# A change to a kernel

A Trainium2 kernel in raw Bass. Each change is traced through the code before it is run; then its result is given, and at the end why.

## The inputs

From the reference program:

~~~python
D_MODEL = 1024
BATCH = 1
SEQ = 256
DEPTH = 2
DEC_BATCH = 8
DEC_SEQ = 8
PAST_LEN = 2048
PAGE_SIZE = 128
PLE_DIM = 256
W_POOL = 512
POOL_WINDOWS = (2, 4, 8, 16)
N_POOL_GROUPS = 4
POOL_GROUP = W_POOL // N_POOL_GROUPS
POOL_BUF = max(POOL_WINDOWS) - 1
W_SCONV = 512
SCONV_K = 3
W_CCONV = 512
CCONV_K = 31
D_FF = 2816
N_BRANCH = 3
IN_COLS = W_POOL + 3 * W_SCONV + 2 * W_CCONV + N_BRANCH * D_MODEL
EPS = 1e-6
kernel_name = "hybrid_pool_shortconv_conformer_decoder_step"
~~~

The reference program's inputs, by name, type and shape:

~~~text
x_prompt: float32 [1, 256, 1024]
x_sample: float32 [8, 8, 1024]
p_prompt: float32 [2, 1, 256, 256]
p_sample: float32 [2, 8, 8, 256]
state_pool: float32 [2, 8, 15, 512]
state_sconv: float32 [2, 8, 2, 512]
state_cconv: float32 [2, 8, 30, 512]
g_f1_pre: float32 [2, 1024]
w_f1_gate: float32 [2, 1024, 2816]
w_f1_up: float32 [2, 1024, 2816]
w_f1_down: float32 [2, 2816, 1024]
g_f1_post: float32 [2, 1024]
g_mix_pre: float32 [2, 1024]
w_in: float32 [2, 1024, 6144]
pool_w: float32 [2, 4, 128, 128]
pool_scale: float32 [2, 512]
w_pool_out: float32 [2, 512, 1024]
sc_conv: float32 [2, 3, 512]
w_sc_out: float32 [2, 512, 1024]
cf_conv: float32 [2, 31, 512]
cf_conv_b: float32 [2, 512]
cf_ln_g: float32 [2, 512]
cf_ln_b: float32 [2, 512]
w_cf_out: float32 [2, 512, 1024]
w_o: float32 [2, 1024, 1024]
g_mix_post: float32 [2, 1024]
g_f2_pre: float32 [2, 1024]
w_f2_gate: float32 [2, 1024, 2816]
w_f2_up: float32 [2, 1024, 2816]
w_f2_down: float32 [2, 2816, 1024]
g_f2_post: float32 [2, 1024]
g_ple_pre: float32 [2, 1024]
w_ple_gate: float32 [2, 1024, 1024]
w_ple_proj: float32 [2, 256, 1024]
g_ple_post: float32 [2, 1024]
g_final: float32 [1024]
~~~

## The kernel

This version passes the check below. Parts that the changes do not touch are left out, as marked.

~~~python
from contextlib import ExitStack
import concourse.bass as bass
from concourse import mybir
F32 = mybir.dt.float32
F32R = mybir.dt.float32r
ALU = mybir.AluOpType
ACT = mybir.ActivationFunctionType
P = 128
DEPTH = 2
D = 1024
DFF = 2816
W = 512
PLE = 256
SEQ, NSEQ, SLEN = 256, 8, 8
T = SEQ + NSEQ * SLEN
TPAD = 384
DT, FT, WT, PT = D // P, DFF // P, W // P, PLE // P
EPS = 1e-6
CK, SK, WMAX = 31, 3, 16
CH, SH, AH = CK - 1, SK - 1, WMAX - 1
# ... lines 21 to 57 left out
RING3 = 4
_COLS = [("g_f1_post", DT), ("g_mix_pre", DT), ("g_mix_post", DT), ("g_f2_pre", DT), ("g_f2_post", DT),
         ("g_ple_pre", DT), ("g_ple_post", DT), ("g_next", DT), ("pool_scale", WT), ("cf_conv_b", WT),
         ("cf_ln_g", WT), ("cf_ln_b", WT), ("sc_conv", SK * WT), ("cf_conv", CK * WT)]
COL = {n: sum(k for _, k in _COLS[:i]) for i, (n, _) in enumerate(_COLS)}
NCOL = sum(k for _, k in _COLS)
FIRST_G = DEPTH * NCOL
# ... lines 65 to 68 left out
def trunk(nc, x, par, side, early, w_proj, streams, y, states):
    with ExitStack() as ctx:
        def sb(name, cols, dt=F32, where=ctx):
            return where.enter_context(nc.sbuf_tensor(name, [P, *cols], dt))
        def sem(name):
            return ctx.enter_context(nc.semaphore(name))
# ... lines 75 to 83 left out
        sg = sb("sg", [RING3, T])
        sq = sb("sq", [2, T])
        ssq = sb("ssq", [TPAD])
        rb = sb("rb", [T])
        pars = sb("pars", [NPAR])
        cur = sb("cur", [NCOL])
        ones = sb("ones", [P])
# ... lines 91 to 102 left out
            mid_hi = sb("mid_hi", [FT, T], F32R, ffn)
            mid_lo = sb("mid_lo", [FT, T], F32R, ffn)
        cbuf = sb("cbuf", [WT, padded(CH)])
        sbuf = sb("sbuf", [WT, padded(SH)])
        abuf = sb("abuf", [WT, padded(AH)])
        bg = sb("bg", [WT, T])
        cc = sb("cc", [WT, T])
# ... lines 110 to 116 left out
        ps = ctx.enter_context(nc.psum_tensor("ps", [P, 8, 512], F32))
        STATB = 7
        bc = ps[:, STATB, 64:64 + T]
        FIRST_BANKS = (4, 5, 6, 3)
# ... lines 121 to 137 left out
        squared = sem("squared")
        f_out = sem("f_out")
        summed = sem("summed")
# ... lines 141 to 146 left out
        step_t = sem("step_t")
        h_ready = sem("h_ready")
# ... lines 149 to 194 left out
        def v_moved(L, ph, n):
            return L * NMOVED + MOVED0[ph] + n + 5
        def v_sq(L, name, m):
            return L * NSQ + (m + 1 if name is None else DT + SQ0[name] + m + 1)
# ... lines 199 to 218 left out
        def part(i, buf, hist_rows, tile, at):
            row = buf[:, tile, :]
            return pad_sample(row, hist_rows, at) if i else pad_prompt(row, hist_rows, at)
# ... lines 222 to 228 stand in the diff
            def load_x(c):
                k = slice(c * (DT // 2), (c + 1) * (DT // 2))
                sp.dma_start(h[:, k, :], x.rearrange("p (k t) -> p k t", t=T)[:, k, :]).then_inc((loaded, loaded_rest)[c], 16)
            load_x(0)
            def load_pair(L, ph, pair, layer=None):
                src = streams[ph]
                for s in range(2):
                    sp.wait_ge(w_lo, L * NHALF + 4 * (PAIR0[ph] + pair) + 2 * s + 2)
                    row = ((L if layer is None else layer) * PAIRS[ph] + pair) * 2 + s
                    sp.dma_start(raw[:, 2 * s:2 * s + 2, 0:HALF[ph]],
                                 src[bass.ds(row, 1), :, :].rearrange("a p (h n) -> (a p) h n", h=2)
                                 ).then_inc(raw_in[s], 16)
            load_pair(0, "f1_up", 0)
            load_x(1)
            with sp.Fori(0, DEPTH) as L:
# ... lines 244 to 247 left out
                for ph, n, _ in PHASES:
# ... lines 249 to 252 left out
                    if ph == "f2_dn":
                        sp.wait_ge(moved, v_moved(L, "out2", DT - 1))
                        sp.dma_start(proj_raw, w_proj[bass.ds(L, 1), :, :].rearrange("a p n -> (a p) n")).then_inc(proj_in, 16)
                    if n > 2:
                        with sp.Fori(1 if ph == "f1_up" else 0, n) as i:
# ... lines 258 to 261 left out
                load_pair(L + 1, "f1_up", 0, layer=DEPTH - 1)
        @block.tensor
        def _(pe):
# ... lines 265 to 272 left out
            def pair_of_x(L, ph, pair, moved0, between={}, stat=None, banks_free=False, xl=None):
                for j in range(4):
                    wait_half(L, ph, pair, j)
                    if j < 3 and banks_free:
                        pass
                    else:
                        pe.wait_ge(moved, moved0 + j - 4)
                    for k in range(DT):
                        if xl is not None and j == 0:
                            pe.wait_ge(x_ready, xl + k + 1)
                        mm = products(ps[:, j, 0:T], j, k * P, x_hi[:, k, :], x_lo[:, k, :], k == 0, k == DT - 1)
                    mm.then_inc(halves_done, 1)
                    if j in between:
                        between[j](L, stat)
            def first_pair(L, ph, xl, stat):
                half = DT // 2
                def some(j, ks):
                    for k in ks:
                        mm = products(ps[:, FIRST_BANKS[j], 0:T], j, k * P, x_hi[:, k, :], x_lo[:, k, :], k == 0, k == DT - 1)
                    return mm
                for j in range(3):
                    wait_half(L, ph, 0, j)
                for k in range(half):
                    pe.wait_ge(x_ready, xl + k + 1)
                    for j in range(3):
                        some(j, [k])
                wait_half(L, ph, 0, 3)
                if ph == "pg":
                    pe.wait_ge(proj_act, (L + 1) * (DT - PROJ_DVE))
                some(3, range(half))
                for k in range(half, DT):
                    pe.wait_ge(x_ready, xl + k + 1)
                    for j in range(2):
                        mm = some(j, [k])
# ... lines 307 to 325 stand in the diff
                for t in range(3):
                    n = min(P, T - t * P)
                    mm = pe.matmul(ps[:, STATB, 64 + t * P:64 + t * P + n], rinv[:, t:t + 1].broadcast_to([P, P]),
                                   ident[:, 0:n], start=True, stop=True)
                mm.then_inc(bc_full, 1)
            def down(L, ph, banks_left, which, n):
                with pe.Fori(0, PAIRS[ph]) as i:
                    pe.wait_ge(moved, banks_left)
                    for j in range(4):
                        g, c = j % 2, j // 2
                        wait_half(L, ph, i, j)
                        if c == 0:
                            pe.wait_ge(f_out, v_f(L, n, 2 * i + g - 2))
                        pe.wait_ge(mid_ready, L * 2 * FT + which * FT + 2 + (c + 1) * (FT // 2))
                        for k in range(FT // 2):
                            m = c * (FT // 2) + k
                            mm = products(ps[:, g, 0:T], j, k * P, mid_hi[:, m, :], mid_lo[:, m, :], m == 0, m == FT - 1)
                        mm.then_inc(halves_done, 1)
            def narrow(L, ph, kt, rhs_hi, rhs_lo):
                for j in range(4):
                    wait_half(L, ph, 0, j)
                    for c in range(2):
                        q = 2 * j + c
                        pe.wait_ge(moved, v_moved(L, ph, q) - 4)
                        for k in range(kt):
                            mm = products(ps[:, q % 4, 0:T], j, k * 2 * P + c * P, rhs_hi[:, k, :], rhs_lo[:, k, :],
                                          k == 0, k == kt - 1)
                    mm.then_inc(halves_done, 1)
# ... lines 354 to 360 stand in the diff
                keep_warm(WARM_SUM)
                sums(L, "post1")
# ... lines 363 to 369 stand in the diff
                pe.wait_ge(yb_ready, L * WT + WT)
                narrow(L, "out0", WT, y0_hi, y0_lo)
                pair_of_x(L, "gate1", 0, v_moved(L, "gate1", 0))
                def pool_products(L, _):
                    pe.wait_ge(pw_split, L * 2 + 4)
                    for g in range(WT):
                        pe.wait_ge(pm_ready, L * WT + g + 1)
                        if g == 3:
                            pe.wait_ge(moved, v_moved(L, "gate1", 4))
                        out = ps[:, POOLW_BANKS[g], 0:T]
# ... lines 380 to 383 left out
                pair_of_x(L, "gate1", 1, v_moved(L, "gate1", 4), {1: pool_products})
                pe.wait_ge(moved, v_moved(L, "poolw", WT - 1))
# ... lines 386 to 388 left out
                pair_of_x(L, "gate2", 0, v_moved(L, "gate2", 0), {2: sums, 3: spread}, "ln")
                pair_of_x(L, "gate2", 1, v_moved(L, "gate2", 4))
# ... lines 391 to 393 left out
                pair_of_x(L, "wo", 0, v_moved(L, "out2", 8), xl=v_x(L, "m", -1))
                for j in range(4):
                    wait_half(L, "wo", 1, j)
                    pe.wait_ge(f_out, v_f(L, 1, j))
                    for k in range(DT):
                        mm = products(ps[:, j, 0:T], j, k * P, x_hi[:, k, :], x_lo[:, k, :], k == 0, k == DT - 1)
                    mm.then_inc(halves_done, 1)
                keep_warm(WARM_SUM)
                sums(L, "post2")
# ... lines 403 to 409 stand in the diff
                def project(q):
                    if q == 5:
                        pe.wait_ge(f_out, v_f(L, 2, DT - 1))
                    if q == DT - 1:
                        pe.wait_ge(proj_act, L * (DT - PROJ_DVE) + 1)
                    for k in range(PT):
                        c = (2 * PT * (q // 2) + 2 * k + q % 2) * P
                        ph, pl = p_hi[:, k * T:(k + 1) * T], p_lo[:, k * T:(k + 1) * T]
                        out = ps[:, PROJ_BANKS[q], 0:T]
                        pe.matmul(out, proj_hi[:, c:c + P], ph, start=k == 0, stop=False)
                        pe.matmul(out, proj_hi[:, c:c + P], pl, start=False, stop=False)
                        mm = pe.matmul(out, proj_lo[:, c:c + P], ph, start=False, stop=k == PT - 1)
                    mm.then_inc(proj_done, 1)
# ... lines 423 to 425 left out
                sums(L, "post3")
                project(2)
                spread(L, "post3")
                for q in range(3, DT):
# ... lines 430 to 436 stand in the diff
                keep_warm(WARM_X)
            sums(DEPTH, None)
            spread(DEPTH, None)
        @block.scalar
        def _(act):
            def split(L, ph, pair, j):
                if j % 2 == 0:
                    act.wait_ge(raw_in[j // 2], (L * NPAIR + PAIR0[ph] + pair + 1) * 16)
                act.wait_ge(halves_done, v_half(L, ph, pair, j))
                n = HALF[ph]
                act.activation(w_hi_sb[:, j, 0:n], raw[:, j, 0:n], ACT.Copy).then_inc(w_hi, 1)
            def square(src, L, name, m, par):
                act.wait_ge(summed, v_sq(L, name, m - 2))
                act.activation(sq[:, par, :], src, ACT.Square).then_inc(squared, 1)
            def finish_root(L, name):
                act.wait_ge(stat_full, v_stat(L, name))
                twice = 4.0 if name in ("post1", "post3") else 1.0
                width = W if name == "ln" else D
                e = eps[:, 1:2] if twice == 4.0 else eps[:, 0:1]
                act.activation(root[:, :], ps[:, STATB, 0:3], ACT.Sqrt, bias=e, scale=twice / width).then_inc(root_ready, 1)
            def keep_rb(L, name):
                act.wait_ge(bc_full, v_stat(L, name))
                act.activation(rb[:, :], bc, ACT.Copy).then_inc(rb_ready, 1)
            def output(src, L, name, m, par, gain):
                square(src, L, name, m, par)
                act.activation(f[:, bass.ds(m, 1), :] if not isinstance(m, int) else f[:, m, :], src, ACT.Copy,
                               scale=cur[:, bass.ds(COL[gain] + m, 1)] if not isinstance(m, int)
                               else cur[:, COL[gain] + m:COL[gain] + m + 1]).then_inc(f_out, 1)
            def last_output(src, L, name, m, par, gain, nxt):
                square(src, L, name, m, par)
# ... lines 467 to 478 stand in the diff
            def chase(L, n, pre, gain):
                if n == 2:
                    keep_product(L, 3)
                    keep_product(L, 4)
                for m in range(1, DT + 1):
                    if m < DT:
                        act.wait_ge(h_ready, L * 4 * DT + n * DT + m + 1)
                        if n == 2:
                            act.wait_ge(proj_done, x_over_proj(L, m))
                        act.activation(x_hi[:, m, :], h[:, m, :], ACT.Copy,
# ... lines 489 to 504 stand in the diff
                act.activation(out, src, ACT.Sigmoid).then_inc(sig, 1)
            def up_step(L, ph, nxt, pair, prev_pair, split_from=0):
                for j in range(4):
                    if j >= split_from:
                        split(L, nxt, pair, j)
                    if j % 2 == 1:
                        sigmoid(sg[:, j // 2, :], ga[:, j // 2, :], L, ph, 4 * prev_pair + j - 1)
            def down_step(L, ph, nxt, pair, prev_pair, name, gain, last=False):
                for j in range(4):
                    if j >= 2:
                        act.wait_ge(halves_done, v_half(L, ph, prev_pair, j) + 4)
                        if j == 3 and last:
                            last_output(ps[:, 1, 0:T], L, name, DT - 1, 1, gain, (L, nxt, pair))
                            break
# ... lines 519 to 525 stand in the diff
                    act.activation(pw_hi[:, :], pw_raw, ACT.Copy).then_inc(pw_hi_ready, 1)
                with act.Fori(2, PAIRS[up]) as i:
                    up_step(L, up, up, i, i - 1)
                up_step(L, up, dn, 0, PAIRS[up] - 1)
                if up == "f2_up":
                    act.wait_ge(proj_in, L * 16 + 16)
                    act.wait_ge(halves_done, v_half(L, up, PAIRS[up] - 1, 3) + 4)
                    act.activation(proj_hi, proj_raw, ACT.Copy).then_inc(proj_hi_ready, 1)
                act.preload_act_table(ACT.Sqrt)
                with act.Fori(1, PAIRS[dn]) as i:
                    down_step(L, dn, dn, i, i - 1, name, gain)
                down_step(L, dn, after, 0, PAIRS[dn] - 1, name, gain, last=True)
            tap_of_3 = iter(range(1, CK))
            def product3(L):
# ... lines 540 to 545 left out
                if k > RING3:
                    act.wait_ge(tap3, L * (CK - 1) + k - RING3)
                c = COL["cf_conv"] + k * WT + 3
                for i in range(2):
                    op = act.activation(tok(i, sg[:, k % RING3, :]), part(i, cbuf, CH, 3, k), ACT.Copy, scale=cur[:, c:c + 1])
                op.then_inc(prod3, 1)
            def gates(L, ph, group, name, m0, nxt, pair):
                for j in range(4):
                    split(L, nxt, pair, j)
# ... lines 555 to 558 left out
            for m in range(DT):
                if m == 0:
                    act.wait_ge(loaded, 32)
                if m == DT // 2:
                    for j in range(4):
                        split(0, "f1_up", 0, j)
                    act.wait_ge(loaded_rest, 16)
                act.activation(x_hi[:, m, :], h[:, m, :], ACT.Copy,
                               scale=pars[:, FIRST_G + m:FIRST_G + m + 1]).then_inc(xhi_ready, 1)
                if m >= 2:
                    act.wait_ge(summed, m - 1)
                act.activation(sq[:, m % 2, :], h[:, m, :], ACT.Square).then_inc(squared, 1)
            with act.Fori(0, DEPTH) as L:
                keep_norm(L, None, "f1_up")
                act.wait_ge(par_ready, L + 1)
                ffn(L, "f1_up", "f1_dn", "glu", "post1", "g_f1_post")
                chase(L, 0, "pre1", "g_mix_pre")
                keep_norm(L, "pre1", "glu")
# ... lines 577 to 583 stand in the diff
                            act.activation(sg[:, j // 2, :], gb[:, j // 2, :], ACT.Sigmoid).then_inc(sig, 1)
                for nxt in (("short", 1), ("pool", 0), ("bgate", 0), ("gate0", 0)):
                    for j in range(4):
                        split(L, *nxt, j)
# ... lines 588 to 600 left out
                for j in range(4):
                    split(L, "out1", 0, j)
                    sigmoid(gate[:, 4 + j, :], ga[:, j % 2, :], L, *(("gate1", 4 + j) if j < 2 else ("gate1b", j - 2)))
                    if j == 1:
                        for g in range(WT):
                            act.wait_ge(poolw_done, L * WT + g + 1)
                            act.activation(y0_hi[:, g, :], ps[:, POOLW_BANKS[g], 0:T], ACT.Copy,
                                           scale=cur[:, COL["pool_scale"] + g:COL["pool_scale"] + g + 1]).then_inc(ya_hi, 1)
                for j in range(4):
                    split(L, "gate2", 0, j)
                for j in range(4):
                    split(L, "gate2", 1, j)
                    if j < 2:
                        for t in (2 * j, 2 * j + 1):
                            act.wait_ge(ln_step, L * 3 * WT + t + 1)
                            square(cc[:, t, :], L, "ln", t, t % 2)
# ... lines 617 to 621 left out
                for t in range(WT):
                    act.wait_ge(ln_step, L * 3 * WT + WT + t + 1)
                    act.activation(sg[:, t, :], cc[:, t, :], ACT.Sigmoid,
                                   scale=cur[:, COL["cf_ln_g"] + t:COL["cf_ln_g"] + t + 1],
                                   bias=cur[:, COL["cf_ln_b"] + t:COL["cf_ln_b"] + t + 1]).then_inc(ln_sig, 1)
                for j in range(4):
                    split(L, "out2", 0, j)
                    sigmoid(gate[:, 4 + j, :], ga[:, j % 2, :], L, "gate2", 4 + j)
                    if j < 2:
                        for t in (j, j + 2):
                            act.wait_ge((silu_even, silu_odd)[j], L * 2 + t // 2 + 1)
                            act.activation(y1_hi[:, t, :], cc[:, t, :], ACT.Copy).then_inc(yc_hi, 1)
                for j in range(4):
                    if j < 3:
                        split(L, "wo", 0, j)
                    for m in (2 * j, 2 * j + 1):
                        act.wait_ge(added, L * 2 * DT + DT + m + 1)
                        act.activation(x_hi[:, m, :], f[:, m, :], ACT.Copy).then_inc(xhi_ready, 1)
                act.preload_act_table(ACT.Sqrt)
                split(L, "wo", 0, 3)
                for pair, nxt in ((0, ("wo", 1)), (1, ("f2_up", 0))):
                    for j in range(4):
                        act.wait_ge(halves_done, v_half(L, "wo", pair, j) + 4)
                        if pair == 1 and j == 3:
                            last_output(ps[:, 3, 0:T], L, "post2", DT - 1, 1, "g_mix_post", (L, "f2_up", 0))
                            break
                        output(ps[:, j, 0:T], L, "post2", 4 * pair + j, j % 2, "g_mix_post")
                        split(L, *nxt, j)
                chase(L, 1, "pre2", "g_f2_pre")
                keep_norm(L, "pre2", "f2_up")
                act.wait_ge(staged, L * 6 + 6)
                act.dma_start(states[bass.ds(L, 1), :, :].rearrange("a p n -> (a p) n"), hist[:, :]).then_inc(stored, 16)
                ffn(L, "f2_up", "f2_dn", "pg", "post3", "g_f2_post")
                chase(L, 2, "pre3", "g_ple_pre")
# ... lines 656 to 662 stand in the diff
                    sigmoid(sg[:, m % RING3, :], ga[:, m % 2, :], L, "pg", m)
                    if m:
                        act.wait_ge(ple_out, L * DT + m)
                        output(gate[:, m - 1, :], L, "post4", m - 1, (m - 1) % 2, "g_ple_post")
                    if pair == 1 and j < 2:
                        split(L + 1, "f1_up", 0, j)
                act.wait_ge(ple_out, L * DT + DT)
                last_output(gate[:, DT - 1, :], L, "post4", DT - 1, 1, "g_ple_post", (L + 1, "f1_up", 0))
# ... lines 671 to 679 left out
        def _(dve):
            def split(L, ph, pair, j):
                dve.wait_ge(w_hi, v_half(L, ph, pair, j))
                n = HALF[ph]
                dve.tensor_tensor(w_lo_sb[:, j, 0:n], raw[:, j, 0:n], w_hi_sb[:, j, 0:n].bitcast(F32),
                                  ALU.subtract).then_inc(w_lo, 1)
            def add_square(L, name, m, par, src=None):
# ... lines 687 to 712 stand in the diff
                    else:
                        dve.wait_ge(xhi_ready, v_xhi(L, b, m))
                    dve.scalar_tensor_tensor(x_lo[:, m, :], h[:, m, :], cur[:, g + m:g + m + 1],
                                             x_hi[:, m, :].bitcast(F32), ALU.mult, ALU.subtract).then_inc(x_ready, 1)
# ... lines 717 to 719 left out
                invert(L, post)
                if n == 2:
                    keep_product(L, 2)
# ... lines 723 to 753 stand in the diff
            def up_step(L, ph, which, nxt, pair, prev_pair, banks, split_from=0):
                for j in range(4):
                    g = j // 2
                    dve.wait_ge(halves_done, v_half(L, ph, prev_pair, j) + 4)
                    if j % 2 == 0:
                        dve.wait_ge(mid_ready, L * 2 * FT + which * FT + 2 * prev_pair + g + 1)
                    move((ga, gb)[j % 2][:, g, :], banks[j])
                    if j >= split_from:
# ... lines 762 to 773 stand in the diff
                    dve.tensor_tensor(pw_lo[:, :], pw_raw, pw_hi[:, :].bitcast(F32), ALU.subtract).then_inc(pw_split, 1)
                with dve.Fori(2, PAIRS[up]) as i:
                    up_step(L, up, which, up, i, i - 1, range(4))
                up_step(L, up, which, dn, 0, PAIRS[up] - 1, range(4))
                if up == "f2_up":
# ... lines 779 to 783 left out
                down_step(L, after, 0, PAIRS[dn] - 1, name, last=True)
            def gate_step(L, ph, group, pair, nxt, sname, m0, banks=range(4), taps=(), short=False):
                for j in range(4):
# ... lines 787 to 789 left out
                    split(L, *nxt, j)
# ... lines 791 to 795 left out
            def long_taps(L, n):
                for _ in range(n):
                    k, t = next(todo)
                    c = COL["cf_conv"] + k * WT + t
                    if k == 0:
                        dve.wait_ge(glu_ready, L * WT + t + 1)
                    for i in range(2):
                        src, dst = part(i, cbuf, CH, t, k), tok(i, cc[:, t, :])
                        if k == 0:
                            b = COL["cf_conv_b"] + t
                            dve.tensor_scalar(dst, src, cur[:, c:c + 1], cur[:, b:b + 1], ALU.mult, ALU.add).then_inc(tap, 1)
                        else:
                            dve.wait_ge(tap, L * NTAP + 2 * TAP_AT[k - 1, t] + i + 1)
                            dve.scalar_tensor_tensor(dst, src, cur[:, c:c + 1], dst, ALU.mult, ALU.add).then_inc(tap, 1)
            NC3 = (2 * SK + 1) * WT
            def short_conv(L, t):
                dve.wait_ge(cv_ready, L * WT + t + 1)
                for k in range(SK):
                    c = COL["sc_conv"] + k * WT + t
                    for i in range(2):
                        src, dst = part(i, sbuf, SH, t, k), tok(i, f[:, t, :])
                        if k == 0:
                            dve.tensor_scalar(dst, src, cur[:, c:c + 1], None, ALU.mult).then_inc(c3, 1)
                        else:
                            dve.wait_ge(c3, L * NC3 + 2 * SK * t + 2 * (k - 1) + i + 1)
                            dve.scalar_tensor_tensor(dst, src, cur[:, c:c + 1], dst, ALU.mult, ALU.add).then_inc(c3, 1)
            def short_gate(L, t):
                dve.wait_ge(c3, L * NC3 + 2 * SK * (t + 1))
                dve.wait_ge(moved, v_moved(L, "bgate", t))
                dve.tensor_tensor(f[:, t, :], f[:, t, :], bg[:, t, :], ALU.mult).then_inc(c3, 1)
            dve.memset(ssq[:, T:TPAD], 0.0).then_inc(w_lo, 4)
            dve.memset(ones[:, :], 1.0).then_inc(moved, 4)
# ... lines 828 to 830 left out
            for m in range(DT):
                if m == 0:
                    dve.wait_ge(loaded, 32)
                if m == DT // 2:
                    for j in range(4):
                        split(0, "f1_up", 0, j)
# ... lines 837 to 840 left out
                add_square(0, None, m, m % 2)
            with dve.Fori(0, DEPTH) as L:
                dve.wait_ge(x_ready, L * NX + DT)
                dve.tensor_copy(cur[:, :], pars[:, bass.ds(L * NCOL, NCOL)]).then_inc(par_ready, 1)
                dve.wait_ge(par_ready, L + 1)
                keep_norm(L, 0, None, "f1_up")
                ffn(L, "f1_up", "f1_dn", "glu", 0, "post1")
                boundary(L, 0, "b1", "post1", "pre1", "g_mix_pre", (L, "glu", 0))
                keep_norm(L, 1, "pre1", "glu")
                for n, (ph, pair, nxt) in enumerate([("glu", 0, ("glu", 1)), ("glu", 1, ("short", 0)),
                                                     ("short", 0, ("short", 1)), ("short", 1, ("pool", 0))]):
                    for j in range(4):
                        dve.wait_ge(halves_done, v_half(L, ph, pair, j) + 4)
# ... lines 854 to 860 stand in the diff
                dve.wait_ge(hist_in, L * 6 + 6)
                for j in range(4):
                    dve.wait_ge(halves_done, v_half(L, "pool", 0, j) + 4)
                    dve.tensor_tensor(part(0, abuf, AH, j, AH), prompt(ps[:, j, 0:T]), prompt(rb), ALU.mult)
                    dve.tensor_tensor(part(1, abuf, AH, j, AH), sample(ps[:, j, 0:T]), sample(rb), ALU.mult).then_inc(moved, 1)
                    split(L, "bgate", 0, j)
                    long_taps(L, 3)
                for j in range(4):
                    dve.wait_ge(halves_done, v_half(L, "bgate", 0, j) + 4)
                    move(bg[:, j, :], j)
# ... lines 871 to 876 left out
                for j in range(4):
                    dve.wait_ge(halves_done, v_half(L, "out0", 0, j) + 4)
                    for m in (2 * j, 2 * j + 1):
                        dve.wait_ge(sig, v_sig(L, "gate0", m))
                        dve.tensor_tensor(f[:, m, :], ps[:, m % 4, 0:T], gate[:, m, :], ALU.mult).then_inc(moved, 1)
# ... lines 882 to 884 left out
                for j in range(4):
# ... lines 886 to 889 left out
                    if j == 1:
                        for g in range(WT):
                            dve.wait_ge(ya_hi, L * WT + g + 1)
                            c = COL["pool_scale"] + g
# ... lines 894 to 896 left out
                def add_branch(b, nxt, xlo):
                    for j in range(4):
# ... lines 899 to 902 left out
                        for m in (2 * j, 2 * j + 1):
# ... lines 904 to 907 left out
                            dve.tensor_tensor(gb[:, m % 2, :], ps[:, m % 4, 0:T], gate[:, m, :], ALU.mult).then_inc(moved, 1)
# ... lines 909 to 917 left out
                for t in range(WT):
                    dve.tensor_tensor(cc[:, t, :], cc[:, t, :], bc, ALU.subtract).then_inc(ln_step, 1)
                for j in range(4):
# ... lines 921 to 926 left out
                    if j < 2:
                        add_square(L, "ln", 2 * j, 0)
                        add_square(L, "ln", 2 * j + 1, 1)
                dve.wait_ge(bc_full, v_stat(L, "ln"))
                for t in range(WT):
                    dve.tensor_tensor(cc[:, t, :], cc[:, t, :], bc, ALU.mult).then_inc(ln_step, 1)
                for t in range(WT):
                    dve.wait_ge(ln_sig, L * WT + t + 1)
                    g, b = COL["cf_ln_g"] + t, COL["cf_ln_b"] + t
                    dve.tensor_scalar(cc[:, t, :], cc[:, t, :], cur[:, g:g + 1], cur[:, b:b + 1], ALU.mult, ALU.add).then_inc(ln_step, 1)
                for t in (0, 2):
                    dve.wait_ge(ln_step, L * 3 * WT + 2 * WT + t + 1)
                    dve.tensor_tensor(cc[:, t, :], cc[:, t, :], sg[:, t, :], ALU.mult).then_inc(silu_even, 1)
                for j in range(4):
# ... lines 941 to 944 left out
                    if j == 0:
                        for t in (0, 2):
                            dve.wait_ge(yc_hi, L * WT + t // 2 + 1)
                            dve.tensor_tensor(y1_lo[:, t, :], cc[:, t, :], y1_hi[:, t, :].bitcast(F32), ALU.subtract).then_inc(yc_even, 1)
# ... lines 949 to 956 stand in the diff
                ffn(L, "f2_up", "f2_dn", "pg", 1, "post3")
                boundary(L, 2, "b3", "post3", "pre3", "g_ple_pre", (L, "pg", 0))
                keep_norm(L, 3, "pre3", "pg")
                def embed(m):
                    dve.wait_ge(sig, v_sig(L, "pg", m))
                    dve.tensor_tensor(gate[:, m, :], gate[:, m, :], sg[:, m % RING3, :], ALU.mult).then_inc(ple_out, 1)
                for m in range(DT):
                    pair, j = divmod(m, 4)
                    dve.wait_ge(halves_done, v_half(L, "pg", pair, j) + 4)
                    if m >= 2:
                        dve.wait_ge(sig, v_sig(L, "pg", m - 2))
                    move(ga[:, m % 2, :], (FIRST_BANKS if pair == 0 else range(4))[j])
                    if m >= 1:
# ... lines 970 to 980 stand in the diff
            for m in range(DT):
                c = COL["g_next"] + m
                dve.scalar_tensor_tensor(f[:, m, :], h[:, m, :], cur[:, c:c + 1], rb[:, :], ALU.mult, ALU.mult).then_inc(y_ready, 1)
        @block.gpsimd
        def _(pool):
# ... lines 986 to 995 stand in the diff
                    n = (L * 2 * FT + which * FT + m) * 3
                    pool.wait_ge(moved, v_moved(L, ph, 4 * pair + 2 * g + 1))
                    pool.tensor_tensor(gb[:, g, :], ga[:, g, :], gb[:, g, :], ALU.mult).then_inc(swi, 1)
                    pool.wait_ge(swi, n + 1)
                    pool.wait_ge(sig, v_sig(L, "f1" if which == 0 else "f2", m))
                    pool.tensor_tensor(gb[:, g, :], gb[:, g, :], sg[:, g, :], ALU.mult).then_inc(swi, 1)
# ... lines 1002 to 1009 left out
            def add3(L, n=1):
                for _ in range(n):
# ... lines 1012 to 1017 left out
                    pool.tensor_tensor(cc[:, 3, :], cc[:, 3, :], sg[:, k % RING3, :], ALU.add).then_inc(tap3, 1)
            def pooling(L, g):
                n = L * NPS + steps[g]
                w, wide = 2 << g, padded(AH)
                src, s = abuf[:, g, :], 0
                pool.wait_ge(moved, v_moved(L, "pool", g))
                for k in range(g + 1):
                    a, d = 2 * (1 << k) - 1, 1 << k
                    dst = win[:, k % 2, :]
                    pool.tensor_tensor(dst[:, a:wide], src[:, a:wide], src[:, a - d:wide - d], ALU.add).then_inc(pstep, 1)
# ... lines 1028 to 1031 left out
                    src = dst
                c = COUNTS + g * AH
                pool.tensor_tensor(src[:, AH:AH + w - 1], src[:, AH:AH + w - 1], pars[:, c:c + w - 1], ALU.mult).then_inc(pstep, 1)
                s += 1
                wait_alone(pstep, n + s)
                pool.tensor_scalar(src[:, AH:wide], src[:, AH:wide], 1.0 / w, None, ALU.mult).then_inc(pstep, 1)
# ... lines 1038 to 1040 left out
                pool.tensor_tensor(prompt(pmf), pad_prompt(src, AH, AH), pad_prompt(a, AH, AH), ALU.subtract).then_inc(pstep, 1)
                pool.tensor_tensor(sample(pmf), pad_sample(src, AH, AH), pad_sample(a, AH, AH), ALU.subtract).then_inc(pstep, 1)
# ... lines 1043 to 1054 left out
            pool.memset(sg[:, 1, :], 0.0).then_inc(f_out, 2)
            pool.memset(sg[:, 0, :], 0.0).then_inc(pw_split, 2)
            pool.wait_ge(const_ready, 4)
            pool.affine_select(out=ident[:, :], in_=ident[:, :], compare_op=ALU.not_equal, fill=1.0, base=0,
                               pattern=[[-1, P]], channel_multiplier=1).then_inc(const_ready, 1)
            pool.wait_ge(const_ready, 5)
            pool.memset(gb[:, 0, :], 0.0).then_inc(const_ready, 1)
# ... lines 1062 to 1068 stand in the diff
                    pool.memset(buf[:, :, 0:k], 0.0).then_inc(hist_in, 1)
                    for t in range(WT):
                        cp = pool.tensor_copy(pad_sample(buf[:, t, :], k, 0, k),
# ... lines 1072 to 1074 left out
                for t in range(WT):
                    pool.wait_ge(sig, v_sig(L, "glu", t))
                    for view in (0, 1):
                        dst = pad_sample(cbuf[:, t, :], CH, CH) if view else pad_prompt(cbuf[:, t, :], CH, CH)
                        pick = sample if view else prompt
                        op = pool.tensor_tensor(dst, pick(ga[:, t % 2, :]), pick(sg[:, t % 2, :]), ALU.mult)
                    op.then_inc(glu_ready, 1)
                for t in range(WT):
                    pool.wait_ge(moved, v_moved(L, "short", 2 * t + 1))
# ... lines 1084 to 1113 left out
                def add_branch(b):
                    for m in range(DT):
                        pool.wait_ge(moved, v_moved(L, f"out{b}", m))
                        if b == 2:
                            pool.wait_ge(added, L * 2 * DT + m + 1)
                        pool.tensor_tensor(f[:, m, :], f[:, m, :], gb[:, m % 2, :], ALU.add).then_inc(added, 1)
                for t in range(1, WT):
# ... lines 1121 to 1125 left out
                    pool.tensor_tensor(pmf[:, :], cc[:, 0, :] if t == 1 else pmf[:, :], cc[:, t, :], ALU.add).then_inc(ln_sum, 1)
                add_branch(1)
                for t in (1, 3):
                    pool.wait_ge(ln_step, L * 3 * WT + 2 * WT + t + 1)
                    pool.tensor_tensor(cc[:, t, :], cc[:, t, :], sg[:, t, :], ALU.mult).then_inc(silu_odd, 1)
                for t in (1, 3):
# ... lines 1132 to 1148 stand in the diff
def _slots(halves):
    import numpy as np
    d, n, t = halves.shape[:3]
    a = halves.reshape(d, n // 2, 2, t, P, P).transpose(0, 1, 4, 2, 3, 5)
    return np.ascontiguousarray(a.reshape(d * (n // 2), P, 2 * t * P))
def _layout(i):
# ... lines 1155 to 1168 left out
    st["glu"], st["short"] = _slots(pairs(blk(4), blk(5))), _slots(pairs(blk(1), blk(3)))
# ... lines 1170 to 1176 left out
    st["pg"] = _slots(_tiles(i["w_ple_gate"], DT, DT).swapaxes(1, 2))
# ... lines 1178 to 1181 left out
    nxt = np.concatenate([i["g_f1_pre"][1:], i["g_final"][None]])
    blocks = []
    for l in range(DEPTH):
        src = dict({n: i[n][l] for n, _ in _COLS if n != "g_next"}, g_next=nxt[l])
# ... lines 1186 to 1231 left out
~~~

## The check

Each version is built for the chip and then run in the instruction-level simulator with its race detector on. The run must end, and the outputs must be finite and agree with the reference within bounds. A version can fail by a data race, a semaphore race, a deadlock, NaN or inf, wrong values, a read of memory that it has not written, or a refusal by the build. The simulator fills memory that was never written with NaN and refuses most reads of bytes that still belong to an earlier tile. The race detector takes semaphore waits and drains, with what follows from them, as order. Queue order serves between TensorE's matmuls and transposes, except in the row-tile case below; on another engine it does not order a compute instruction's write after an earlier compute instruction's read, whatever the distance. It also counts as data races, when nothing orders them, two engines on one PSUM bank and 32-partition quadrant, reads included; two matmuls from different row tiles of one tiling mode into one bank and quadrant; and two Pool instructions in which different Q7 cores both read or both write the same 16 partitions, the cores being counted from each operand's start partition. A wait on an engine's compute instruction covers its earlier compute instructions. Most reads of SBUF or PSUM bytes last written under another tensor's name are refused, padding included.

## Change 1, to the kernel above

~~~diff
--- before.py
+++ after.py
@@ -222,7 +222,8 @@
         def tok(i, row):
             return sample(row) if i else prompt(row)
         STEP = [ga[:, 0, :], ga[:, 1, :], gb[:, 0, :], gb[:, 1, :]]
-        CHASE_SQ = [sg[:, i, :] for i in range(RING3)] + [sq[:, i, :] for i in range(2)]
+        CHASE_SQ = [bg[:, i, :] for i in range(WT)] + [cc[:, i, :] for i in range(WT)]
+        TAILED = ("post1", "post2", "post3", "post4")
         @block.sync
         def _(sp):
             sp.dma_start(pars[:, :], par).then_inc(loaded, 16)
@@ -307,19 +308,25 @@
                         if k == DT - 1:
                             mm.then_inc(halves_done, 1)
                 some(2, range(half, DT)).then_inc(halves_done, 1)
-                some(3, [half])
+                some(3, range(half, DT - 1))
                 sums(L, stat)
-                some(3, range(half + 1, DT - 1))
-                spread(L, stat)
                 some(3, [DT - 1]).then_inc(halves_done, 1)
             def keep_warm(n):
                 for _ in range(n):
                     pe.matmul(ps[:, FIRST_BANKS[2], 0:P], ident[:, :], ident[:, :], start=True, stop=True)
             def sums(L, name):
                 n = WT if name == "ln" else DT
+                tailed = name in TAILED
                 pe.wait_ge(summed, v_sq(L, name, n - 1))
                 for t in range(3):
-                    mm = pe.matmul(ps[:, STATB, t:t + 1], ssq[:, t * P:(t + 1) * P], ones[:, 0:1], start=True, stop=True)
+                    mm = pe.matmul(ps[:, STATB, t:t + 1], ssq[:, t * P:(t + 1) * P], ones[:, 0:1], start=t == 0,
+                                   stop=not tailed, skip_group_check=True)
+                if tailed:
+                    pe.wait_ge(squared, v_sq(L, name, n - 1))
+                    for t in range(3):
+                        n = min(P, T - t * P)
+                        mm = pe.matmul(ps[0:n, STATB, t:t + 1], sq[:, 1, t * P:t * P + n], ones[:, 0:1], start=False,
+                                       stop=True, skip_group_check=True)
                 mm.then_inc(stat_full, 1)
             def spread(L, name):
                 pe.wait_ge(rinv_ready, v_stat(L, name))
@@ -354,7 +361,7 @@
             pe.wait_ge(const_ready, 6)
             with pe.Fori(0, DEPTH) as L:
                 first_pair(L, "f1_up", L * NX, None)
-                pair_of_x(L, "f1_up", 1, v_moved(L, "f1_up", 4), banks_free=True)
+                pair_of_x(L, "f1_up", 1, v_moved(L, "f1_up", 4), {0: spread}, None, banks_free=True)
                 with pe.Fori(2, PAIRS["f1_up"]) as i:
                     pair_of_x(L, "f1_up", i, v_moved(L, "f1_up", 4 * i))
                 down(L, "f1_dn", v_moved(L, "f1_up", 4 * PAIRS["f1_up"] - 3), 0, 0)
@@ -363,7 +370,7 @@
                 spread(L, "post1")
                 keep_warm(WARM_X)
                 first_pair(L, "glu", v_x(L, "b1", -1), "pre1")
-                pair_of_x(L, "glu", 1, v_moved(L, "glu", 4), banks_free=True)
+                pair_of_x(L, "glu", 1, v_moved(L, "glu", 4), {0: spread}, "pre1", banks_free=True)
                 for ph in ("short", "pool", "bgate", "gate0"):
                     for i in range(PAIRS[ph]):
                         pair_of_x(L, ph, i, v_moved(L, ph, 4 * i))
@@ -403,7 +410,7 @@
                 spread(L, "post2")
                 keep_warm(WARM_X)
                 first_pair(L, "f2_up", v_x(L, "b2", -1), "pre2")
-                pair_of_x(L, "f2_up", 1, v_moved(L, "f2_up", 4), banks_free=True)
+                pair_of_x(L, "f2_up", 1, v_moved(L, "f2_up", 4), {0: spread}, "pre2", banks_free=True)
                 with pe.Fori(2, PAIRS["f2_up"]) as i:
                     pair_of_x(L, "f2_up", i, v_moved(L, "f2_up", 4 * i))
                 down(L, "f2_dn", v_moved(L, "f2_up", 4 * PAIRS["f2_up"] - 3), 1, 2)
@@ -430,7 +437,7 @@
                     project(q)
                 pe.wait_ge(proj_dve, L * PROJ_DVE + PROJ_DVE)
                 first_pair(L, "pg", v_x(L, "b3", -1), "pre3")
-                pair_of_x(L, "pg", 1, v_moved(L, "pg", 4), banks_free=True)
+                pair_of_x(L, "pg", 1, v_moved(L, "pg", 4), {0: spread}, "pre3", banks_free=True)
                 keep_warm(2 * WARM_SUM)
                 sums(L, "post4")
                 spread(L, "post4")
@@ -467,12 +474,12 @@
                 if name == "post4":
                     act.preload_act_table(ACT.Sqrt)
                 else:
-                    split(*nxt, 3)
+                    act.activation(f[:, m, :], src, ACT.Copy, scale=cur[:, COL[gain] + m:COL[gain] + m + 1]).then_inc(f_out, 1)
                 finish_root(L, name)
                 if name == "post4":
+                    act.activation(f[:, m, :], src, ACT.Copy, scale=cur[:, COL[gain] + m:COL[gain] + m + 1]).then_inc(f_out, 1)
                     split(*nxt, 2)
-                    split(*nxt, 3)
-                act.activation(f[:, m, :], src, ACT.Copy, scale=cur[:, COL[gain] + m:COL[gain] + m + 1]).then_inc(f_out, 1)
+                split(*nxt, 3)
             def keep_product(L, q):
                 act.wait_ge(proj_done, L * DT + q + 1)
                 act.activation(gate[:, q, :], ps[:, PROJ_BANKS[q], 0:T], ACT.Copy).then_inc(proj_act, 1)
@@ -489,16 +496,15 @@
                                        scale=cur[:, COL[gain] + m:COL[gain] + m + 1]).then_inc(xhi_ready, 1)
                     else:
                         act.wait_ge(h_ready, L * 4 * DT + n * DT + m)
-                    if m > len(CHASE_SQ):
-                        act.wait_ge(summed, v_sq(L, pre, m - 1 - len(CHASE_SQ)))
-                    act.activation(CHASE_SQ[(m - 1) % len(CHASE_SQ)], h[:, m - 1, :], ACT.Square).then_inc(squared, 1)
+                    act.activation(CHASE_SQ[m - 1], h[:, m - 1, :], ACT.Square).then_inc(squared, 1)
                     if n == 2 and m + 4 < DT:
                         keep_product(L, m + 4)
             def keep_norm(L, pre, ph):
                 split(L, ph, 1, 0)
+                split(L, ph, 1, 1)
                 finish_root(L, pre)
                 act.preload_act_table(ACT.Sigmoid)
-                split(L, ph, 1, 1)
+                split(L, ph, 1, 2)
                 keep_rb(L, pre)
             def sigmoid(out, src, L, ph, n):
                 act.wait_ge(moved, v_moved(L, ph, n))
@@ -519,7 +525,7 @@
                         output(ps[:, j % 2, 0:T], L, name, 2 * prev_pair + j % 2, j % 2, gain)
                     split(L, nxt, pair, j)
             def ffn(L, up, dn, after, name, gain):
-                up_step(L, up, up, 1, 0, split_from=2)
+                up_step(L, up, up, 1, 0, split_from=3)
                 if up == "f1_up":
                     act.wait_ge(early_in, L * 16 + 16)
                     act.activation(p_hi[:, :], p_raw, ACT.Copy).then_inc(pw_hi_ready, 1)
@@ -577,7 +583,7 @@
                 for pair in range(2):
                     nxt = [("glu", 1), ("short", 0)][pair]
                     for j in range(4):
-                        if pair or j >= 2:
+                        if pair or j >= 3:
                             split(L, nxt[0], nxt[1], j)
                         if j % 2 == 1:
                             act.wait_ge(moved, v_moved(L, "glu", 4 * pair + j))
@@ -656,7 +662,7 @@
                 keep_norm(L, "pre3", "pg")
                 for m in range(DT):
                     pair, j = divmod(m, 4)
-                    if pair == 0 and j >= 2:
+                    if pair == 0 and j >= 3:
                         split(L, "pg", 1, j)
                     if m >= 4:
                         act.wait_ge(ple_out, L * DT + m - 3)
@@ -687,26 +693,30 @@
                 dve.wait_ge(squared, v_sq(L, name, m))
                 first = isinstance(m, int) and m == 0
                 src = sq[:, par, :] if src is None else src
+                ends = name in TAILED and isinstance(m, int) and m == DT - 2
                 if first:
                     dve.tensor_copy(ssq[:, 0:T], src).then_inc(summed, 1)
                 else:
                     dve.wait_ge(summed, v_sq(L, name, m - 1))
-                    dve.tensor_tensor(ssq[:, 0:T], ssq[:, 0:T], src, ALU.add).then_inc(summed, 1)
+                    dve.tensor_tensor(ssq[:, 0:T], ssq[:, 0:T], src, ALU.add).then_inc(summed, 2 if ends else 1)
             def invert(L, name):
                 dve.wait_ge(root_ready, v_stat(L, name))
                 dve.reciprocal(rinv[:, :], root[:, :]).then_inc(rinv_ready, 1)
             def keep_product(L, q):
                 dve.wait_ge(proj_done, L * DT + q + 1)
                 dve.tensor_copy(gate[:, q, :], ps[:, PROJ_BANKS[q], 0:T]).then_inc(proj_dve, 1)
-            EARLY_ADDS = 5
             def boundary(L, n, b, post, pre, gain, nxt):
                 g = COL[gain]
+                before = L * 4 * DT + n * DT
                 def step(i):
                     if i >= len(STEP):
-                        dve.wait_ge(h_ready, L * 4 * DT + n * DT + i - len(STEP) + 1)
+                        dve.wait_ge(h_ready, before + i - len(STEP) + 1)
                     if i == DT - 1:
                         dve.wait_ge(f_out, v_f(L, n, i))
                     dve.tensor_tensor(STEP[i % len(STEP)], f[:, i, :], bc, ALU.mult).then_inc(step_t, 1)
+                def new_h(i):
+                    dve.wait_ge(step_t, before + i + 1)
+                    dve.tensor_tensor(h[:, i, :], h[:, i, :], STEP[i % len(STEP)], ALU.add).then_inc(h_ready, 1)
                 def x_low(m):
                     if m == 0:
                         dve.wait_ge(x0_hi, L * 4 + n + 1)
@@ -723,31 +733,30 @@
                 dve.wait_ge(bc_full, v_stat(L, post))
                 dve.wait_ge(f_out, v_f(L, n, DT - 2))
                 step(0)
-                dve.wait_ge(step_t, L * 4 * DT + n * DT + 1)
-                dve.tensor_tensor(h[:, 0, :], h[:, 0, :], STEP[0], ALU.add).then_inc(h_ready, 1)
-                step(1)
-                dve.wait_ge(h_ready, L * 4 * DT + n * DT + 1)
+                new_h(0)
+                dve.wait_ge(h_ready, before + 1)
                 if n == 2:
                     dve.wait_ge(proj_done, x_over_proj(L, 0))
                 dve.tensor_scalar(x_hi[:, 0, :], h[:, 0, :], cur[:, g:g + 1], None, ALU.mult).then_inc(x0_hi, 1)
+                step(1)
                 x_low(0)
-                step(2)
-                for i in range(2, DT + 1):
-                    if i + 1 < DT:
-                        step(i + 1)
+                new_h(1)
+                for i in range(2, DT):
+                    step(i)
+                    new_h(i)
                     x_low(i - 1)
                     if i == 4:
                         if n == 3:
                             dve.wait_ge(w_lo, v_half(L + 1, "f1_up", 0, 2) + 4)
                         split(*nxt, 3)
-                    if 3 <= i < 3 + EARLY_ADDS:
-                        add_square(L, pre, i - 3, None, CHASE_SQ[i - 3])
-                for m in range(EARLY_ADDS, DT):
-                    add_square(L, pre, m, None, CHASE_SQ[m % len(CHASE_SQ)])
+                x_low(DT - 1)
+                for m in range(DT):
+                    add_square(L, pre, m, None, CHASE_SQ[m])
             def keep_norm(L, n, pre, ph):
                 split(L, ph, 1, 0)
+                split(L, ph, 1, 1)
                 invert(L, pre)
-                split(L, ph, 1, 1)
+                split(L, ph, 1, 2)
                 dve.wait_ge(rb_ready, L * 4 + n + 1)
             def move(out, bank):
                 dve.tensor_tensor(out, ps[:, bank, 0:T], rb[:, :], ALU.mult).then_inc(moved, 1)
@@ -762,12 +771,12 @@
                         split(L, nxt, pair, j)
             def down_step(L, nxt, pair, prev_pair, name, last=False):
                 for j in range(4):
-                    if j >= 2:
+                    if j == 2 or j == 3 and not last:
                         add_square(L, name, 2 * prev_pair + j % 2, j % 2)
                     if j < 3 or not last:
                         split(L, nxt, pair, j)
             def ffn(L, up, dn, after, which, name):
-                up_step(L, up, which, up, 1, 0, FIRST_BANKS, split_from=2)
+                up_step(L, up, which, up, 1, 0, FIRST_BANKS, split_from=3)
                 if up == "f1_up":
                     dve.wait_ge(pw_hi_ready, L * 2 + 2)
                     dve.tensor_tensor(p_lo[:, :], p_raw, p_hi[:, :].bitcast(F32), ALU.subtract).then_inc(pw_split, 1)
@@ -854,7 +863,7 @@
                         if j % 2 == 0 and n > 0:
                             dve.wait_ge(glu_ready if n < 3 else cv_ready, L * WT + (2 * n - 2 if n < 3 else 0) + j // 2 + 1)
                         move((ga, gb)[j % 2][:, j // 2, :], FIRST_BANKS[j] if n == 0 else j)
-                        if n or j >= 2:
+                        if n or j >= 3:
                             split(L, *nxt, j)
                         if n >= 1:
                             long_taps(L, 3 if n > 1 else (1, 3, 3, 3)[j])
@@ -949,8 +958,8 @@
                 add_branch(2, ("wo", 0), True)
                 for pair, nxt in ((0, ("wo", 1)), (1, ("f2_up", 0))):
                     for j in range(4):
-                        add_square(L, "post2", 4 * pair + j, j % 2)
                         if pair == 0 or j < 3:
+                            add_square(L, "post2", 4 * pair + j, j % 2)
                             split(L, *nxt, j)
                 boundary(L, 1, "b2", "post2", "pre2", "g_f2_pre", (L, "f2_up", 0))
                 keep_norm(L, 2, "pre2", "f2_up")
@@ -970,11 +979,10 @@
                         embed(m - 1)
                     if m >= 2:
                         add_square(L, "post4", m - 2, m % 2)
-                    if pair == 0 and j >= 2:
+                    if pair == 0 and j >= 3:
                         split(L, "pg", 1, j)
                 embed(DT - 1)
-                for m in (DT - 2, DT - 1):
-                    add_square(L, "post4", m, m % 2)
+                add_square(L, "post4", DT - 2, 0)
                 boundary(L, 3, "b4", "post4", "pre4", "g_next", (L + 1, "f1_up", 0))
             invert(DEPTH, None)
             dve.wait_ge(rb_ready, DEPTH * 4 + 1)
@@ -986,10 +994,6 @@
             def wait_alone(s, value):
                 pool.wait_ge(s, value)
                 pool.sem_inc(tick, 1)
-            def update_h(L, n):
-                for m in range(1, DT):
-                    pool.wait_ge(step_t, L * 4 * DT + n * DT + m + 1)
-                    pool.tensor_tensor(h[:, m, :], h[:, m, :], STEP[m % len(STEP)], ALU.add).then_inc(h_ready, 1)
             def hidden(L, ph, which, pair):
                 for g in range(2):
                     m = 2 * pair + g
@@ -1062,7 +1066,6 @@
             with pool.Fori(0, DEPTH) as L:
                 with pool.Fori(0, PAIRS["f1_up"]) as i:
                     hidden(L, "f1_up", 0, i)
-                update_h(L, 0)
                 wait_alone(side_in, L * 16 + 16)
                 at = 0
                 for buf, k in ((cbuf, CH), (sbuf, SH), (abuf, AH)):
@@ -1132,17 +1135,14 @@
                     pool.wait_ge(yc_hi, L * WT + 2 + t // 2 + 1)
                     pool.tensor_tensor(y1_lo[:, t, :], cc[:, t, :], y1_hi[:, t, :].bitcast(F32), ALU.subtract).then_inc(yc_odd, 1)
                 add_branch(2)
-                update_h(L, 1)
                 with pool.Fori(0, PAIRS["f2_up"]) as i:
                     hidden(L, "f2_up", 1, i)
-                update_h(L, 2)
                 wait_alone(w_lo, v_half(L, "pg", 1, 3) + 4)
                 for j in range(3):
                     pool.wait_ge(w_hi, v_half(L + 1, "f1_up", 0, j))
                     n = HALF["f1_up"]
                     pool.tensor_tensor(w_lo_sb[:, j, 0:n], raw[:, j, 0:n], w_hi_sb[:, j, 0:n].bitcast(F32),
                                        ALU.subtract).then_inc(w_lo, 1)
-                update_h(L, 3)
 def _tiles(w, rows, cols):
     w = w.reshape(*w.shape[:-2], rows, P, cols, P)
     return w.swapaxes(-3, -2)
~~~

### Trace

1. Hunks in order.
- `CHASE_SQ` becomes the eight rows of `bg` and `cc`; `TAILED` is new.
- `first_pair`: `spread` leaves it; `sums` moves after bank 3's products up to DT-2.
- `sums`: bank 7 columns 0..2, start only at t=0; for tailed names three more matmuls read `sq[:, 1, :]`.
- Four `pair_of_x(.., 1, ..)` calls run `spread` after half 0.
- `last_output`: the `f` copy comes before `finish_root` (after it for post4), `split(*nxt, 3)` last.
- `chase`: the wait on `summed` goes. `keep_norm` (ACT and DVE) splits halves 0, 1, 2; users start at 3.
- `add_square`: +2 at m=6 of a tailed name; callers drop m=7.
- `boundary`: all h updates on DVE.
- Pool: `update_h` and its four calls go, one of them before the `cbuf`/`sbuf`/`abuf` memsets.

2. `sums`, post1. T=320. For t=0,1,2 the stationary operand is 128 columns of `ssq`, so all four quadrants of bank 7 are written. t=0 has start and clears the bank's bits; t=1 and t=2 touch other columns with clear bits and overwrite. The tail has n=128,128,64 with start=False on `ps[0:n, STATB, t:t+1]`, where bits are set, and adds. This is the Trainium skill's PSUM rule that a matmul without first_mm adds where the bit is set. For t=2, partitions 64..127 stand for padding tokens. Operands are F32 SBUF and legal. The sums are right.

3. Does `summed` still count? Adds m=0..5 give +1 each (+6), m=6 gives +2 (+8). `sums` waits for `v_sq(.., 7)`, which is +8. ACT's square 7 waits for `v_sq(.., 5)`, +6. `squared` still receives eight. In `down_step`, `last` has the integer m = 2*3+0 = 6, so `ends` holds; wo ends at m=6; post4 runs m=0..5 in the loop (m-2) and then 6. The counts agree.

4. Can `sq[:, 1, :]` be overwritten while PE reads it? PE waits on `squared` +8. The next writer is a later ACT square, after `finish_root` waited on `stat_full`, which the last tail matmul raises. Closed by `act.wait_ge(stat_full, v_stat(L, name))`.

5. Does the moved `spread` deadlock? PE reaches it after pair 1 half 0, which needs w_hi and w_lo of half 0. Both engines split half 0 first in `keep_norm`. DVE then splits half 1, waiting on ACT's half 1, which waits on pair 0's half 1; that is raised before `sums`. `invert` needs `root_ready`, ACT needs `stat_full`, and `sums` precedes. Half 2 of pair 1 needs pair 0's half 2 and `raw_in[1]`, whose load needs pair 0's half-3 split at i == 4 of the boundary. Then bc_full, rb_ready and the moves follow. PE's first wait on `moved` is at j=3, past the spread. No cycle.

6. Bank 7. `sums(pre)` writes while DVE reads `bc` in step(7)? `summed` +8 is raised after step(7) on DVE, and the wait covers earlier instructions. `spread` against ACT's root read: `rinv_ready` follows `root_ready`. Closed.

7. Bank 1 after f1_dn: ACT's `f` copy reads bank 1; PE rewrites it in pair 1 half 1, after a split that ACT issues later than the copy. For post2, bank 3's copy precedes `split(*nxt, 3)`, which PE waits for before bank 3. Closed.

8. `boundary`, n=0, L=0, before=0. step(0) gives step_t 1; new_h(0) waits for 1, h_ready 1. x_hi[0] after h_ready 1. step(1), x_low(0), new_h(1) waits step_t 2. i=2: step(2), new_h(2), x_low(1), which reads h[1] after xhi_ready; ACT had waited h_ready 2, so the write is ordered. i=4: step(4) rewrites STEP[0] after h_ready 1. i=7: step(7) waits f_out and h_ready 4. x_low(7) follows. Eight increments each. Correct.

9. `CHASE_SQ`: ACT writes row m-1, DVE reads it after `squared`. Each of eight rows is used once per boundary, so the dropped wait is not needed within one. The next writers (`move` into bg, taps into cc, mid, and ACT's own `chase` for pre4 after pre3) come after DVE's adds; Pool's hidden waits on `moved`. Closed for printed users; views of these rows in lines left out cannot be judged.

10. Removed `update_h`, waits that go with it. Before, Pool waited for `step_t` up to L*32+8 after the f1_up hidden loop. Each step follows `bc_full` of post1, hence `sums` and all f1_dn matmuls. What follows now? `wait_alone(side_in, L * 16 + 16)`, then `pool.memset(buf[:, :, 0:k], 0.0)` on cbuf, sbuf and abuf.

11. Does anything live in those bytes? `mid_hi = sb("mid_hi", [FT, T], F32R, ffn)` is entered on a separate, inner stack `ffn` at deeper indentation; `cbuf`, `sbuf`, `abuf`, `bg`, `cc` come after it at the outer level. An inner stack that closes there returns mid's bytes. mid is 2*22*320*4 = 56320 bytes; cbuf 4*590*4 = 9440, sbuf 5408, abuf 7280, bg and cc 5120 each: 32368 bytes, all inside mid. So cbuf lies over `mid_hi`'s first rows, on this reading of the scope.

12. Who reads mid then? `down(L, "f1_dn", ...)` on PE reads `mid_hi[:, m, :]` for m=0..21 in each of four pairs. Pool finishes hidden for m=21 while PE has only begun f1_dn, since the second part waits for `mid_ready` of all tiles. Pool waits nowhere for halves_done of f1_dn. Could `side_in` supply it? It is a DMA count whose issue lies in lines left out; 16 per layer, and nothing printed ties it to the end of f1_dn. If the load is issued early in the layer, Pool zeroes and fills history columns in mid_hi during all four pairs.

13. Other removed calls: update_h(L,1) is followed by hidden, which waits `moved`; update_h(L,2) by `wait_alone(w_lo, v_half(L, "pg", 1, 3) + 4)`; update_h(L,3) by the next layer's hidden, on `moved`. These three close.

14. Weighing. Sums, counts, splits and the boundary hold. The removal of `update_h(L, 0)` takes away the only printed order between PE's reads of mid in f1_dn and Pool's memset and copies into cbuf, sbuf and abuf. The unordered write and read would be met first, in layer 0, as a data race; wrong values or a refused read under another name would be its consequence. The remaining doubt is the unprinted place of the side load and the close of `ffn`. The forecast is a data race.

Verdict before the run: it fails with a data race (chance of passing: 24 in 100).

### Result

The version read memory that it had not written, or went out of bounds.

~~~text
RuntimeError: Attempt to read data for sbuf tensor mid_hi (id: 32) accessed memory that's potentially conflicting with
  - cbuf (line 72, 
~~~

## Trying a fix

Step 12 found it: `down` still reads `mid_hi` (id 32) when Pool's memset has given bytes to `cbuf`. The message is cut after "line 72". Pool needs the last `step_t` wait of the removed `update_h(L, 0)`, without its adds; steps 0 to 7 follow f1_dn through post1's `bc_full`.

~~~diff
--- before.py
+++ after.py
@@ -1067,4 +1067,5 @@
                 with pool.Fori(0, PAIRS["f1_up"]) as i:
                     hidden(L, "f1_up", 0, i)
+                pool.wait_ge(step_t, L * 4 * DT + DT)
                 wait_alone(side_in, L * 16 + 16)
                 at = 0
~~~

The eighth step of boundary 0 follows `bc_full`, so PE has finished its `mid_hi` and `mid_lo` reads before Pool writes `cbuf`. DVE reaches that step without any later Pool work, so no cycle arises, and the count matches eight steps in each of four boundaries. The h updates stay on DVE. The remaining risk is a second fault in the tail sums or in the bytes of `bg` and `cc`, which the early stop hid. Chance of passing: 80 in 100.

The patched version passed the check.

The run confirms that the added wait removes the refused read in the simulator; the patched version was not run on a chip. It cures the fault, since f1_dn's matmuls precede `bc_full`. It adds more order than needed: `step(0)` already follows `bc_full`, so by the printed lines `L * 4 * DT + 1` at the same place would do. The lines that issue the DMA behind `side_in` are left out, so that `side_in` did not hold Pool back rests on the two runs, not on printed code. What it gives up is Pool's memsets beside steps 1 to 7. The h updates stay on DVE.

## Why change 1 failed

The deciding rule is the check's own: most reads of SBUF or PSUM bytes last written under another tensor's name are refused, and PE's read of `mid_hi` here is one of them. Before the change, `update_h(L, 0)` kept Pool behind `step_t`, and so behind f1_dn. On a chip the order is needed too: the Trainium skill's overview says that the engines run in parallel, synchronized only through semaphores, and calls unsynced access to the same memory a real hazard. Zeros or history could replace activations that PE has yet to read.

The trace in hindsight. The forecast was wrong in its class, not its place. Steps 10 to 12 reach the lines, the overlap and the lost wait, and they hold. The sums of step 11 hold as well: 9440 + 5408 + 7280 + 5120 + 5120 = 32368 bytes, against 2 * 28160 = 56320 for both mid tensors.

Step 14 goes wrong: "The unordered write and read would be met first, in layer 0, as a data race", with a refused read only "its consequence". It assumed, without testing, that the race report comes before the ownership check. Step 11 had just shown two names on the same bytes, and step 12 had Pool writing there between PE's repeated reads of `mid_hi[:, m, :]`. A read after the memset was to be expected, and here such a read was refused. The patched version passed with one wait added, which bears out the lost order as the fault.

To carry over. When a block of work is taken off an engine, check whether its waits also kept that engine's later reads and writes off bytes that another engine still uses, under the same tensor's name or another's. If the late access is a read under the old tensor's name, the ownership refusal can come instead of a race report.
